# A change to a kernel

A Trainium2 kernel in raw Bass. Each change is traced through the code before it is run; then its result is given, and at the end why.

## The inputs

From the reference program:

~~~python
D_MODEL = 1024
BATCH = 1
SEQ = 512
DEPTH = 1
HG_HEADS = 4
HG_DIM = 128
HG_WIDTH = HG_HEADS * HG_DIM
HG_CHUNK = 64
AT_HEADS = 8
AT_KV_GROUPS = 2
AT_HEAD_DIM = 64
AT_WIDTH = AT_HEADS * AT_HEAD_DIM
AT_KV_WIDTH = AT_KV_GROUPS * AT_HEAD_DIM
Q_LORA = 256
IDX_HEADS = 8
IDX_DIM = 64
TOPK_MAX = 256
Q_BLOCK = 128
REL_BUCKETS = 32
REL_MAX_DIST = 128
D_FF = 4 * D_MODEL
EPS = 1e-6
IN_WIDTHS = (HG_WIDTH, HG_WIDTH, HG_WIDTH, HG_WIDTH,
             Q_LORA, AT_KV_WIDTH, AT_KV_WIDTH,
             IDX_DIM, IDX_HEADS,
             D_MODEL, D_MODEL)
IN_COLS = sum(IN_WIDTHS)
kernel_name = "hybrid_hgrn2_dsa_gated_block"
_drawn_inputs = setup_inputs
def setup_inputs(seed: int = 0) -> dict:
    key = jax.random.key(seed)
    ks = jax.random.split(key, 20)
    f32 = jnp.float32
    def w(k, shape, fan_in):
        return jax.random.normal(k, shape, f32) * (fan_in ** -0.5)
    def gain(k, shape):
        return 1.0 + 0.02 * jax.random.normal(k, shape, f32)
    return {
        "x": jax.random.normal(ks[0], (BATCH, SEQ, D_MODEL), f32),
        "attn_norm_g": gain(ks[1], (DEPTH, D_MODEL)),
        "w_in": w(ks[2], (DEPTH, D_MODEL, IN_COLS), D_MODEL),
        "hgrn_lb_logits": jax.random.normal(ks[3], (DEPTH + 1, HG_WIDTH), f32),
        "hgrn_norm_g": gain(ks[4], (DEPTH, HG_WIDTH)),
        "w_up_hgrn": w(ks[5], (DEPTH, HG_WIDTH, D_MODEL), HG_WIDTH),
        "q_norm_g": gain(ks[6], (DEPTH, Q_LORA)),
        "w_uq": w(ks[7], (DEPTH, Q_LORA, AT_WIDTH), Q_LORA),
        "w_iq": w(ks[8], (DEPTH, Q_LORA, IDX_HEADS * IDX_DIM), Q_LORA),
        "idx_k_norm_g": gain(ks[9], (DEPTH, IDX_DIM)),
        "idx_k_norm_b": 0.02 * jax.random.normal(ks[10], (DEPTH, IDX_DIM), f32),
        "rel_bias": 0.5 * jax.random.normal(ks[11], (REL_BUCKETS, AT_HEADS), f32),
        "w_up_attn": w(ks[12], (DEPTH, AT_WIDTH, D_MODEL), AT_WIDTH),
        "w_o": w(ks[13], (DEPTH, D_MODEL, D_MODEL), D_MODEL),
        "mlp_norm_g": gain(ks[14], (DEPTH, D_MODEL)),
        "w_mlp_in": w(ks[15], (DEPTH, D_MODEL, D_FF), D_MODEL),
        "w_mlp_out": w(ks[16], (DEPTH, D_FF, D_MODEL), D_FF),
        "final_norm_g": gain(ks[17], (D_MODEL,)),
    }
def setup_inputs(seed=0):
    import zlib
    import numpy as np
    out = dict(_drawn_inputs(seed))
    spreads = {}
    factors = {'hgrn_norm_g': 8.0,
     'q_norm_g': 6.429,
     'idx_k_norm_g': 6.682,
     'idx_k_norm_b': 7.197,
     'mlp_norm_g': 3.286,
     'final_norm_g': 2.863}
    for name, (base, spread) in spreads.items():
        noise = np.random.default_rng([zlib.crc32(name.encode()), seed]).standard_normal(out[name].shape)
        drawn = base * np.exp(spread * noise) if base else spread * noise
        out[name] = __import__('jax').numpy.asarray(drawn.astype(out[name].dtype))
    for name, factor in factors.items():
        out[name] = (out[name] * factor).astype(out[name].dtype)
    return out
~~~

## The kernel

This version passes the check below. Parts that the changes do not touch are left out, as marked.

~~~python
from contextlib import ExitStack
import numpy as np
import concourse.bass as bass
from concourse import mybir
F32 = mybir.dt.float32
F32R = mybir.dt.float32r
I32 = mybir.dt.int32
ALU = mybir.AluOpType
ACT = mybir.ActivationFunctionType
AX = mybir.AxisListType
P = 128
T = 512
D = 1024
NT = T // P
KD_ = D // P
# ... lines 16 to 19 left out
AH, DH = 8, 64
GR = 2
QL = 256
IH = 8
TOPK = 128
BUCKETS = 32
F = 4 * D
# ... lines 27 to 30 left out
SLAB = 1024
SLOTS = 4
AHEAD = 3
PLAN = ([("hf", j) for j in range(4)] + [("hq", j) for j in range(4)] + [("c0", j) for j in range(4)]
        + [("c1", 0)] + [("hi", j) for j in range(4)] + [("iq", 0)]
        + [("hg", j) for j in range(4)] + [("uq", 0)] + [("ga", j) for j in range(8)] + [("ua", j) for j in range(4)]
        + [("gb", j) for j in range(8)] + [("ub", j) for j in range(4)] + [("wo", j) for j in range(8)])
NPLAN = len(PLAN)
FB = 512
NFB = F // FB
PER_FB = 8
NSLAB = NPLAN + NFB * PER_FB
AT_SLAB = {k: n for n, k in reversed(list(enumerate(PLAN)))}
K_IDENT, K_MASK, K_RESET, K_CAUSAL = 0, P, P + LEVELS * 64, P + LEVELS * 64 + T
K_FLIP = K_CAUSAL + P
# ... lines 46 to 51 stand in the diff
def build(nc, x, slabs, vecs, consts, onehot, rel_bias, final_g, out):
    with ExitStack() as ctx:
        at = [0]
        base = 16512
        def place(name, off_kb, cols, dt=F32, rows=P):
            return nc.alloc_sbuf_tensor_at(name, [rows, cols], dt, offset=base + int(off_kb * 1024))
        def sem(name):
            return ctx.enter_context(nc.semaphore(name))
        raw = [place(f"raw{s}", 4 * s, SLAB) for s in range(SLOTS)]
        whi = [place(f"whi{s}", 16 + 4 * s, SLAB, F32R) for s in range(SLOTS)]
        wlo = [place(f"wlo{s}", 32 + 4 * s, SLAB, F32R) for s in range(SLOTS)]
        hTh = place("hTh", 48, KD_ * T, F32R)
        hTl = place("hTl", 64, KD_ * T, F32R)
# ... lines 65 to 108 left out
        thb = place("thb", 153, KD_ * T)
        mxh = place("mxh", 88, KD_ * T, F32R)
        mxl = place("mxl", 129, KD_ * T, F32R)
        y = place("y", 153, NT * D)
        ys = place("ys", 113, NT * D)
# ... lines 114 to 120 stand in the diff
        ssq, rsq = small[:, 8:12], small[:, 12:16]
        mv, rik = small[:, 16:24], small[:, 24:28]
        wix = small[:, 28:60]
# ... lines 124 to 134 left out
        ssg, r2y = small[:, 242:246], small[:, 246:250]
        ident = cst[:, K_IDENT:K_IDENT + P]
        reset = cst[:, K_RESET:K_RESET + T]
        causal = cst[:, K_CAUSAL:K_CAUSAL + P]
        flip = cst[:, K_FLIP:K_FLIP + P]
# ... lines 140 to 145 stand in the diff
        const_in, fg_in, y_in, out_done = sem("const_in"), sem("fg_in"), sem("y_in"), sem("out_done")
        ident_in, vec_in = sem("ident_in"), sem("vec_in")
        x_in = [sem(f"x_in{t}") for t in range(NT)]
        names = ("sq_done rs_done xn_done hTh_done cqn_done kd_done stat_done mv_done ikn_done wix_done "
                 "cqh_done acc_done causal_done max_done rep_done am_done lbd_done lbs_done lb_done ghg_done "
# ... lines 151 to 157 stand in the diff
        uses = [0] * 8
        def take(b):
            uses[b] += 1
            return b, uses[b] - 1
        tiles = {}
        for n, (kind, j) in enumerate(PLAN):
            if kind in ("c0", "hi", "hg") and j == 0 or kind == "wo" and j % 4 == 0:
                tiles[n] = [None] * NT
            elif kind in ("c0", "hi", "hg", "wo"):
                tiles[n] = n - 1 if isinstance(tiles[n - 1], list) else tiles[n - 1]
            elif kind == "c1":
                tiles[n] = "side"
            elif kind in ("hf", "hq", "ga", "gb"):
# ... lines 171 to 187 left out
        PRO = 1
        tiles = {n: v if v == "side" else [(b, u + PRO) for b, u in v] for n, v in tiles.items()}
# ... lines 190 to 197 left out
        n_hq, n_hi, n_hg, n_ga, n_ua, n_gb, n_ub, n_wo = (
# ... lines 199 to 221 left out
        L_DIAG = 2
# ... lines 223 to 256 left out
        for n in range(NPLAN):
            if n == n_c1:
                c1_bank = nextb()
            for s in side[n]:
# ... lines 261 to 266 left out
                elif s[0] == "top":
# ... lines 268 to 271 left out
        mlp_bank = [(b, PRO + proj_use[b] if b < 4 else uses[b]) for b in range(8)]
        assert len({PRO + v for v in proj_use}) == 1
        MLP_K = [4, 0, 5, 6, 7, 1, 2, 3]
        MB = PRO + proj_use[0] + 1
        MB2 = [uses[4 + t] + 1 for t in range(NT)]
        by_count, seen = {}, 0
        for n, (kind, j) in enumerate(PLAN):
            if kind in ("c0", "hi", "hg", "wo") and j % 4 != 3:
# ... lines 280 to 303 stand in the diff
        SC_OFF = [0, 128, 384, 768]
        def sc_of(i):
            return sc[:, SC_OFF[i]:SC_OFF[i] + W_of(i)]
# ... lines 307 to 310 left out
        def slab_view(t, s, kt):
            return t[s][:, :].rearrange("p (k c) -> p k c", k=kt)
        hTh3 = hTh[:, :].rearrange("p (k t) -> p k t", k=KD_)
        hTl3 = hTl[:, :].rearrange("p (k t) -> p k t", k=KD_)
        cqh3 = cqh[:, :].rearrange("p (k t) -> p k t", k=2)
        cql3 = cql[:, :].rearrange("p (k t) -> p k t", k=2)
        oah3 = oah[:, :].rearrange("p (k t) -> p k t", k=HG)
        oal3 = oal[:, :].rearrange("p (k t) -> p k t", k=HG)
        obh3 = obh[:, :].rearrange("p (k t) -> p k t", k=4)
# ... lines 320 to 325 stand in the diff
        kd5 = kd[:, :].rearrange("p (t g u d) -> p t g u d", t=NT, g=GR, u=2)
        ikn4 = ikn[:, :].rearrange("p (t u d) -> p t u d", t=NT, u=2)
        iks3 = iks[:, :].rearrange("p (t c) -> p t c", t=NT)
# ... lines 329 to 332 left out
        y3 = y[:, :].rearrange("p (t c) -> p t c", t=NT)
        ys3 = ys[:, :].rearrange("p (t c) -> p t c", t=NT)
        xs3 = xs[:, :].rearrange("p (t c) -> p t c", t=NT)
        tha3 = tha[:, :].rearrange("p (m t) -> p m t", m=KD_)
        thb3 = thb[:, :].rearrange("p (m t) -> p m t", m=KD_)
# ... lines 338 to 350 left out
        @block.sync
        def _(sp):
            sp.dma_start(ident, consts[:, K_IDENT:K_IDENT + P]).then_inc(ident_in, 16)
# ... lines 354 to 366 stand in the diff
            sp.dma_start(oneh[:, :], onehot).then_inc(const_in, 16)
            sp.dma_start(rb[:, :], rel_bias).then_inc(const_in, 16)
            for n in range(SLOTS, NPLAN):
                load(n)
                if n == n_hf + 8:
                    for b, u in BK["bias_rows",]:
                        sp.wait_ge(free[b], u + 1)
# ... lines 374 to 382 stand in the diff
                sp.dma_start(out_t[t][:, c], ys3[:, t, c]).then_inc(out_done, 16)
            sp.wait_ge(out_done, 16 * len(parts_out))
        @block.gpsimd
        def _(pool):
            pg = [0]
            def chain(ins):
                pg[0] += 1
                ins.then_inc(S["pool_step"], 1)
                pool.wait_ge(S["pool_step"], pg[0])
            def rsqrt_mean(dst, src, n, width):
                chain(pool.tensor_scalar(dst, src, 1.0 / width, EPS, ALU.mult, ALU.add))
# ... lines 394 to 399 left out
            def do_side(s):
                if s[0] == "prep":
                    pool.wait_ge(S["sq_done"], SQ_CQ + NT)
                    rsqrt_mean(rsq, ssq, NT, QL).then_inc(S["rq_done"], 1)
                    for g in range(GR):
                        src = c03[:, :, QL + DH * g:QL + DH * g + DH].unsqueeze(2).to_broadcast([P, NT, 2, DH])
                        pool.tensor_copy(kd5[:, :, g], src).then_inc(S["kd_done"], 1)
                    pool.wait_ge(S["mv_done"], NT)
                    mv3 = mv.rearrange("p (t c) -> p t c", c=2)
                    rsqrt_mean(rik, mv3[:, :, 1], NT, 1).then_inc(S["rik_done"], 1)
# ... lines 410 to 420 left out
                if s[0] == "attn" and s[1] < NU:
                    u = s[1]
                    i, h = units[u]
                    if u == 0:
# ... lines 425 to 427 left out
                        pool.wait_ge(full[b], n_ + 1)
# ... lines 429 to 435 left out
                    if far:
                        pool.tensor_scalar(bm[u % 2][:, 0:far], sc_of(i)[:, 0:far], bt3[:, h, 0:1], None, ALU.add)
                    pool.tensor_tensor(bm[u % 2][:, far:w], bt3[:, h, WIN - (w - far):WIN], sc_of(i)[:, far:w],
                                       ALU.add).then_inc(S["bm_done"], 1)
# ... lines 440 to 448 stand in the diff
                chain(pool.tensor_tensor(ssf[:, c], ssf[:, c], ssg[:, c], ALU.add))
# ... lines 450 to 461 stand in the diff
            squares = [0]
            def square(src, width, acc):
# ... lines 464 to 466 left out
                act.activation(junk[:, 0:width], src, ACT.Square, accum_out=acc).then_inc(S["sq_done"], 1)
# ... lines 468 to 470 left out
            hi(0)
            act.wait_ge(vec_in, 16)
            for k in range(KD_):
                act.wait_ge(full[k], 1)
# ... lines 475 to 480 left out
            def copy_out(dst, bu, signal, **kw):
                wait_full(bu)
                act.activation(dst, bank[bu[0]][:, :], kw.pop("func", ACT.Copy), **kw).then_inc(S[signal], 1)
            def evict(n):
# ... lines 485 to 502 left out
                if kind in ("iq", "uq"):
                    dst, w, scale, signal = ((iqs_h, TI, 1.0, "iqh_done") if kind == "iq" else
# ... lines 505 to 543 left out
            def do_side(s):
# ... lines 545 to 604 left out
                if k == "bt":
                    wait_full(BK["out", NT - 1][0])
                    act.wait_ge(S["scr_done"], 16)
                    src = bass.AP(tensor=scratch.tensor, offset=0, ap=[[1, P], [BT_LEN, AH], [1, WIN]])
# ... lines 609 to 620 left out
                if k == "attn":
                    u = s[1]
                    bq, btp, bv = BK[s]
                    if btp is not None:
# ... lines 625 to 629 left out
                        act.activation(et[v % 2][:, 0:W_of(i)], bank[6][:, 0:W_of(i)],
                                       ACT.Copy).then_inc(free[6], 1)
# ... lines 632 to 640 left out
            for n in range(NPLAN):
                hi(n + AHEAD)
# ... lines 643 to 648 left out
            for k in MLP_K:
                copy_out(hTh3[:, k, :], mlp_bank[k], "hTh_done", scale=vec[:, V_MLP + k:V_MLP + k + 1])
            for t in range(NT):
# ... lines 652 to 678 stand in the diff
                dve.wait_ge(full[bu[0]], bu[1] + 1)
            for t in range(NT):
                dve.wait_ge(S["rs_done"], t + 1)
                dve.tensor_scalar(xs3[:, t, :], xs3[:, t, :], rsx[:, t:t + 1], None,
                                  ALU.mult).then_inc(S["xn_done"], 1)
            lo(0)
            dve.wait_ge(vec_in, 16)
            dve.tensor_tensor(lbd, vec[:, V_LB0:V_LB0 + 4], vec[:, V_LB1:V_LB1 + 4],
                              ALU.subtract).then_inc(S["lbd_done"], 1)
            dve.tensor_scalar(ghg, vec[:, V_HG:V_HG + 4], 0.5, None, ALU.mult).then_inc(S["ghg_done"], 1)
            def lo_scaled(dst, bu, scale, hi_ap, hi_sem, val):
                dve.wait_ge(S[hi_sem], val)
                dve.scalar_tensor_tensor(out=dst, in0=bank[bu[0]][:, :], scalar=scale, in1=hi_ap.bitcast(F32),
                                         op0=ALU.mult, op1=ALU.subtract).then_inc(free[bu[0]], 1)
# ... lines 693 to 696 left out
            dve.tensor_scalar(oml, lb, -1.0, 1.0, ALU.mult, ALU.add).then_inc(S["lb_done"], 1)
            lo(2)
            def evict(n):
                kind, j = PLAN[n]
                if kind == "hf":
# ... lines 702 to 705 left out
                    dve.tensor_scalar(f, f, oml[:, j:j + 1], lb[:, j:j + 1], ALU.mult, ALU.add).then_inc(S["f_done"], 1)
# ... lines 707 to 709 left out
                    dst, w, scale, hi_sem = ((iqs_h, TI, 1.0, "iqh_done") if kind == "iq" else
                                             (aqs_h, T, DH ** -0.5, "aqh_done"))
# ... lines 712 to 752 left out
                if kind == "wo" and j % 4 == 3:
                    half = j // 4
                    if half == 0:
                        dve.wait_ge(y_in, 16)
                    for t, (b, u) in enumerate(tiles[n]):
                        wait_full((b, u))
                        yy = y3[:, t, half * 512:(half + 1) * 512]
                        dve.scalar_tensor_tensor(out=yy, in0=bank[b][:, :], scalar=0.5, in1=yy,
                                                 op0=ALU.mult, op1=ALU.add).then_inc(free[b], 1)
            def do_side(s):
# ... lines 763 to 799 left out
                if k == "index":
# ... lines 801 to 804 left out
                    r_ = rel[u % 2][:, 0:W_of(i)]
# ... lines 806 to 811 left out
                if k == "top":
                    _, tiles_, r_ = s
# ... lines 814 to 836 left out
                if k == "diff":
                    l = s[1]
                    B, H = 2 << l, 1 << l
# ... lines 840 to 847 left out
                if k == "mul":
                    l = s[1]
                    B, H = 2 << l, 1 << l
# ... lines 851 to 860 left out
                if k == "put":
                    l = s[1]
                    B, H = 2 << l, 1 << l
# ... lines 864 to 867 left out
                    for q, bu in enumerate(BK["mul", l]):
                        if l:
                            last = BK["diag",] if l == L_DIAG + 1 else BK["mul", l - 1]
# ... lines 871 to 874 left out
                        src = bank[bu[0]][:, :].rearrange("p (u n h) -> p u n h", u=8, h=H)
# ... lines 876 to 926 left out
                if k == "attn":
# ... lines 928 to 938 left out
                    if bv is not None:
# ... lines 940 to 947 left out
                        dve.tensor_scalar(ob3[:, i, h * DH:(h + 1) * DH], bank[7][:, 0:DH], resum[:, v % 2:v % 2 + 1],
                                          None, ALU.mult).then_inc(free[7], 1)
                if k == "obT":
                    for q in range(4):
                        b, u = BK[s][q]
                        dve.wait_ge(S["obh_done"], q + 1)
                        dve.tensor_tensor(obl3[:, q, :], bank[b][:, :], obh3[:, q, :].bitcast(F32),
                                          ALU.subtract).then_inc(free[b], 1)
            for n in range(NPLAN):
                first = [s for s in side[n] if s[0] in ("mul", "put")]
# ... lines 958 to 962 left out
                for s in side[n]:
                    if s not in first:
# ... lines 965 to 967 left out
            for q, k in enumerate(MLP_K):
                lo_scaled(hTl3[:, k, :], mlp_bank[k], vec[:, V_MLP + k:V_MLP + k + 1], hTh3[:, k, :], "hTh_done",
                          KD_ + q + 1)
            def final(t):
                dve.wait_ge(S["rf_done"], t + 1)
# ... lines 973 to 1010 stand in the diff
            def wait_free(bu):
                if bu[1]:
                    pe.wait_ge(free[bu[0]], bu[1])
            def three(dst, lh, ll, rh, rl, start, stop):
                pe.matmul(dst, lh, rh, start=start, stop=False)
                pe.matmul(dst, lh, rl, start=False, stop=False)
                return pe.matmul(dst, ll, rh, start=False, stop=stop)
            def transposes(dst_bu, srcs):
                wait_free(dst_bu)
                for q, src in enumerate(srcs):
                    last = pe.transpose(bank[dst_bu[0]][:, q * P:(q + 1) * P], src, ident)
                last.then_inc(full[dst_bu[0]], 1)
            pe.wait_ge(ident_in, 16)
            for t in range(NT):
                pe.wait_ge(S["xn_done"], t + 1)
                for k in range(KD_):
                    ins = pe.transpose(bank[k][:, t * P:(t + 1) * P], xs3[:, t, k * P:(k + 1) * P], ident)
                    if t == NT - 1:
                        ins.then_inc(full[k], 1)
            def token_slab(n, hi_, lo_, ts, k0, first, last):
                s = n % SLOTS
                wh, wl = slab_view(whi, s, 2), slab_view(wlo, s, 2)
# ... lines 1033 to 1052 left out
            def mms(n):
# ... lines 1054 to 1058 left out
                elif kind == "c1":
                    b, u = c1_bank
                    wait_free(c1_bank)
                    wh = whi[s][:, 0:KD_ * (DH + IH)].rearrange("p (k c) -> p k c", k=KD_)
                    wl = wlo[s][:, 0:KD_ * (DH + IH)].rearrange("p (k c) -> p k c", k=KD_)
# ... lines 1064 to 1087 left out
            def do_side(s):
# ... lines 1089 to 1124 left out
                if k == "mul":
                    l = s[1]
                    B, H = 2 << l, 1 << l
# ... lines 1128 to 1191 left out
                if k == "attn":
# ... lines 1193 to 1213 left out
                    if bv is not None:
# ... lines 1215 to 1224 left out
                        ins.then_inc(full[7], 1)
# ... lines 1226 to 1229 left out
            for n in range(NPLAN):
# ... lines 1231 to 1233 left out
            for k in MLP_K[0:5]:
                wait_free(mlp_bank[k])
            for t in range(NT):
                b, u = tiles[n_wo + 7][t]
                pe.wait_ge(free[b], u + 1)
                for k in MLP_K[0:5]:
                    ins = pe.transpose(bank[k][:, t * P:(t + 1) * P], y3[:, t, k * P:(k + 1) * P], ident)
                    if t == NT - 1:
# ... lines 1242 to 1279 stand in the diff
    k[:, K_IDENT:K_IDENT + P] = np.eye(P)
    for l in range(LEVELS):
        half, width = 1 << l, 2 << l
        t = np.arange(P)
        right = t[t % width >= half]
        same = (p[:, None] // width == right[None, :] // width) & (p[:, None] % width < half)
# ... lines 1286 to 1296 left out
def kernel(x, attn_norm_g, w_in, hgrn_lb_logits, hgrn_norm_g, w_up_hgrn, q_norm_g, w_uq, w_iq, idx_k_norm_g,
# ... lines 1298 to 1300 left out
    A = np.ascontiguousarray
# ... lines 1302 to 1318 left out
        elif kind in by_feature:
# ... lines 1320 to 1322 left out
        elif kind in ("iq", "uq"):
            parts.append(iq if kind == "iq" else uq)
        elif kind in ("ua", "ub"):
# ... lines 1326 to 1331 left out
    slabs = A(np.stack([slab(w) for w in parts]))
# ... lines 1333 to 1335 left out
    two = lambda v: np.concatenate([np.asarray(v)[0]] * 2).reshape(1, P).T
# ... lines 1337 to 1347 left out
~~~

## The check

Each version is built for the chip and then run in the instruction-level simulator with its race detector on. The run must end, and the outputs must be finite and agree with the reference within bounds. A version can fail by a data race, a semaphore race, a deadlock, NaN or inf, wrong values, a read of memory that it has not written, or a refusal by the build. The simulator fills memory that was never written with NaN and refuses most reads of bytes that still belong to an earlier tile.

## Change 1, to the kernel above

~~~diff
--- before.py
+++ after.py
@@ -46,6 +46,7 @@
 K_COLS = K_FLIP + P
 V_ATTN, V_MLP, V_Q, V_HG, V_LB0, V_LB1, V_IKG, V_IKB = 0, 8, 16, 18, 22, 26, 30, 31
 V_COLS = 32
+PRODUCTS = (1, 7, 4, 5, 6, 3, 2)
 WIN = 2 * P
 TI = T - P
 BT_LEN = P + WIN
@@ -114,7 +115,15 @@
         hh = place("hh", 169, 4 * T, F32R)
         hl = place("hl", 177, 4 * T, F32R)
         rt = [place(f"rt{i}", 185 + 2 * i, T) for i in range(2)]
-        hv = [place(f"hv{i}", 189 + 2 * i, T) for i in range(2)]
+        hv = place("hv", 136, 4 * T)
+        br = {"11": place("br11", 88, SLAB), "12": place("br12", 92, SLAB),
+              "21": place("br21", 96, SLAB), "22": place("br22", 100, SLAB)}
+        acc = {p: place(f"acc{p}", 104 + 4 * i, SLAB) for i, p in enumerate((1, 4, 5, 6, 3))}
+        wt1, wt2 = place("wt1", 145, SLAB), place("wt2", 149, SLAB)
+        wt4 = place("wt4", 203.5, SLAB)
+        sa, sb, sx = place("sa", 189, T), place("sb", 191, T), place("sx", 197.5, T)
+        ah = [place(f"ah{i}", 169 + 2 * i if i < 4 else 116 + 2 * i, T, F32R) for i in range(7)]
+        al = [place(f"al{i}", 177 + 2 * i if i < 4 else 122 + 2 * i, T, F32R) for i in range(7)]
         fg = place("fg", 193, D)
         junk = place("junk", 203.5, 1024)
         ssx, rsx = small[:, 0:4], small[:, 4:8]
@@ -140,6 +149,7 @@
         bank = [ctx.enter_context(nc.psum_tensor(f"bank{b}", [P, 512], F32)) for b in range(8)]
         scratch = nc.dram_tensor("bias_rows", [AH, BT_LEN], F32).ap()
         raw_in = [sem(f"raw_in{s}") for s in range(SLOTS)]
+        br_in = {k: sem(f"br_in{k}") for k in br}
         hi_done, lo_done, slab_used = sem("hi_done"), sem("lo_done"), sem("slab_used")
         full = [sem(f"full{b}") for b in range(8)]
         free = [sem(f"free{b}") for b in range(8)]
@@ -151,7 +161,8 @@
                  "f_done k_done ln_done scan_done th_done diff_done ex_done xm_done a_zero d0_done d1_done "
                  "e1_done qd_done kk_done ro_done on_done oah_done scr_done bt_in bm_done e_done "
                  "rsum_done obh_done mix_done mxh_done mxl_done hv_done hh_done hl_done fin_done rq_done "
-                 "rik_done ry_done rf_done pool_step iqh_done aqh_done kdh_done ikh_done ikl_done")
+                 "rik_done ry_done rf_done pool_step acc_zero wt_done s_done ah_done al_done mix1_done mix2_done "
+                 "mix3_done ymix_done mix4_done mix5_done iqh_done aqh_done kdh_done ikh_done ikl_done")
         S = {n: sem(n) for n in names.split()}
         SQ_X, SQ_CQ, SQ_HG, SQ_Y, SQ_F = 0, NT, 2 * NT, 2 * NT + 4 * HG, 3 * NT + 4 * HG
         side = {n: [] for n in range(NPLAN)}
@@ -280,24 +291,28 @@
                 seen += 1
                 by_count[n] = seen
         BY_COUNT = seen
-        def used_up(n, it=None):
-            if it is not None:
-                m = n - NPLAN
-                if m in (4, 6):
-                    return slab_used, it * 2 + (BY_COUNT + m // 2 - 1)
-                if m == 5:
-                    return full[7], it + (MB2[3] + 1)
-                if m in (-1, 7):
-                    return full[3], it * 2 + (MB if m == -1 else MB + 2)
-                return full[m], it * 2 + (MB + 1)
+        def used_up(n):
             if n in by_count:
                 return slab_used, by_count[n]
             b, u = c1_bank if tiles[n] == "side" else tiles[n][-1]
             return full[b], u + 1
-        def loop_blocks(eng, body):
-            with eng.Fori(0, NFB - 1, 1) as it:
-                body(it, False)
-            body(NFB - 1, True)
+        NST = NFB - 1
+        WPB = 4 + len(PRODUCTS)
+        PBANKS = ((0, 1), (4, 5), (2, 3), (0, 1), (2, 3), (0, 1), (6, 7))
+        KEPT = (1, 6)
+        USE_B = [4, 4, 3, 3]
+        def in_use(m, it):
+            return it * USE_B[m] + MB
+        def out_use(p, q, it):
+            b = PBANKS[p][q]
+            return it * USE_B[b] + (MB + {0: 1, 3: 2, 5: 3, 2: 1, 4: 2}[p])
+        def product_full(p, q, it):
+            b = PBANKS[p][q]
+            return full[b], it + (MB2[b - 4] + 1) if p in KEPT else out_use(p, q, it) + 1
+        def loop_blocks(eng, body, last):
+            with eng.Fori(0, NST, 1) as it:
+                body(it)
+            last(NST)
         OUT_PARTS = [[slice(0, D)]] * (NT - 1) + [[slice(0, D // 2), slice(D // 2, D)]]
         def W_of(i):
             return (i + 1) * P
@@ -320,6 +335,15 @@
         obl3 = obl[:, :].rearrange("p (k t) -> p k t", k=4)
         mxh3 = mxh[:, :].rearrange("p (k t) -> p k t", k=KD_)
         mxl3 = mxl[:, :].rearrange("p (k t) -> p k t", k=KD_)
+        hv3 = hv[:, :].rearrange("p (k t) -> p k t", k=4)
+        def a_part(r, c):
+            return hv3[:, 2 * c:2 * c + 2, 256 * r:256 * r + 256]
+        def two(t):
+            return t[:, :].rearrange("p (k t) -> p k t", k=2)
+        a_src = [a_part(0, 0), two(sa), a_part(1, 1), two(sb), two(sx), two(sa), a_part(0, 1)]
+        w_src = [br["11"], br["12"], wt4, wt1, wt2, br["22"], br["21"]]
+        w_last = [br["11"], br["21"], br["12"], br["22"]]
+        w_last_in = ["11", "21", "12", "22"]
         hh3 = hh[:, :].rearrange("p (k t) -> p k t", k=4)
         hl3 = hl[:, :].rearrange("p (k t) -> p k t", k=4)
         c03 = c0s[:, :].rearrange("p (t c) -> p t c", t=NT)
@@ -354,13 +378,17 @@
             for t in range(NT):
                 sp.dma_start(xs3[:, t, :], x_t[t]).then_inc(x_in[t], 16)
             sp.dma_start(vec[:, :], vecs).then_inc(vec_in, 16)
-            def load(n, dyn=None):
+            def load(n):
                 s = n % SLOTS
                 if n >= SLOTS:
-                    sp.wait_ge(lo_done, n - SLOTS + 1 if dyn is None else dyn * PER_FB + (n - SLOTS + 1))
-                sp.dma_start(raw[s][:, :], slabs[n] if dyn is None else
-                             slabs[bass.ds(dyn * PER_FB + n, 1), :, :].rearrange("a p c -> (a p) c")
-                             ).then_inc(raw_in[s], 16)
+                    sp.wait_ge(lo_done, n - SLOTS + 1)
+                sp.dma_start(raw[s][:, :], slabs[n]).then_inc(raw_in[s], 16)
+            def mlp_slab(m, it):
+                return slabs[bass.ds(it * PER_FB + (NPLAN + m), 1), :, :].rearrange("a p c -> (a p) c")
+            def load_out(it):
+                for k, m, after in (("11", 4, WPB - 3), ("12", 6, WPB - 5), ("22", 7, WPB - 1), ("21", 5, WPB)):
+                    sp.wait_ge(lo_done, it * WPB + (NPLAN - WPB + after))
+                    sp.dma_start(br[k][:, :], mlp_slab(m, it)).then_inc(br_in[k], 16)
             for n in range(SLOTS):
                 load(n)
             sp.dma_start(cst[:, P:K_COLS], consts[:, P:K_COLS]).then_inc(const_in, 16)
@@ -374,9 +402,17 @@
                     sp.dma_start(scratch, rbias[:, :]).then_inc(S["scr_done"], 16)
             sp.wait_ge(S["mxl_done"], KD_)
             sp.dma_start(fg[:, :], final_g.partition_broadcast(P)).then_inc(fg_in, 16)
-            with sp.Fori(0, NFB, 1) as it:
-                for m in range(PER_FB):
-                    load(NPLAN + m, it)
+            for m in range(4):
+                load(NPLAN + m)
+            b, u = tiles[n_wo + 7][-1]
+            sp.wait_ge(full[b], u + 1)
+            with sp.Fori(0, NST, 1) as it:
+                load_out(it)
+                for m in range(4):
+                    sp.wait_ge(lo_done, it * WPB + (NPLAN + m + 1))
+                    sp.dma_start(raw[(NPLAN + m) % SLOTS][:, :], mlp_slab(m, it + 1)
+                                 ).then_inc(raw_in[(NPLAN + m) % SLOTS], 16)
+            load_out(NST)
             parts_out = [(t, c) for t in range(NT) for c in OUT_PARTS[t]]
             for q, (t, c) in enumerate(parts_out):
                 sp.wait_ge(S["fin_done"], q + 1)
@@ -440,9 +476,52 @@
             for n in range(NPLAN):
                 for s in side[n]:
                     do_side(s)
+            b, u = tiles[n_ub + 3][-1]
+            pool.wait_ge(full[b], u + 1)
+            for p in acc:
+                pool.memset(acc[p][:, :], 0.0).then_inc(S["acc_zero"], 1)
             pool.wait_ge(S["sq_done"], SQ_Y + NT)
             chain(rsqrt_mean(rsy, ssy, NT, D))
             pool.tensor_tensor(r2y, rsy, rsy, ALU.mult).then_inc(S["ry_done"], 1)
+            def block_(it):
+                def arrived(k):
+                    pool.wait_ge(br_in[k], it * 16 + 16)
+                def stepped(signal, val):
+                    pool.wait_ge(S[signal], it * 4 + val)
+                arrived("11")
+                arrived("12")
+                pool.tensor_tensor(wt1[:, :], br["12"][:, :], br["11"][:, :], ALU.subtract).then_inc(S["wt_done"], 1)
+                arrived("22")
+                stepped("wt_done", 1)
+                pool.tensor_tensor(br["12"][:, :], br["22"][:, :], br["12"][:, :], ALU.subtract).then_inc(S["wt_done"], 1)
+                stepped("hv_done", 2)
+                pool.tensor_tensor(two(sa), a_part(0, 0), a_part(1, 0), ALU.subtract).then_inc(S["s_done"], 1)
+                stepped("wt_done", 2)
+                pool.tensor_tensor(wt2[:, :], br["22"][:, :], wt1[:, :], ALU.subtract).then_inc(S["wt_done"], 1)
+                arrived("21")
+                stepped("wt_done", 3)
+                pool.tensor_tensor(wt4[:, :], wt2[:, :], br["21"][:, :], ALU.subtract).then_inc(S["wt_done"], 1)
+                stepped("hv_done", 4)
+                pool.tensor_tensor(two(sb), a_part(1, 0), a_part(1, 1), ALU.add).then_inc(S["s_done"], 1)
+                stepped("s_done", 2)
+                pool.tensor_tensor(two(sx), two(sb), a_part(0, 0), ALU.subtract).then_inc(S["s_done"], 1)
+                stepped("s_done", 3)
+                pool.wait_ge(S["al_done"], it * 7 + 2)
+                pool.tensor_tensor(two(sa), a_part(0, 1), two(sx), ALU.subtract).then_inc(S["s_done"], 1)
+            def last_(it):
+                for q in range(2):
+                    pool.wait_ge(free[q], out_use(5, q, NST - 1) + 1)
+                    pool.wait_ge(free[2 + q], out_use(4, q, NST - 1) + 1)
+                pool.tensor_tensor(acc[6][:, :], acc[6][:, :], acc[1][:, :], ALU.add).then_inc(S["mix1_done"], 1)
+                pool.tensor_tensor(acc[3][:, :], acc[3][:, :], acc[5][:, :], ALU.add).then_inc(S["mix2_done"], 1)
+                pool.wait_ge(S["mix1_done"], 1)
+                pool.wait_ge(S["mix2_done"], 1)
+                pool.tensor_tensor(acc[3][:, :], acc[3][:, :], acc[6][:, :], ALU.add).then_inc(S["mix3_done"], 1)
+                for q in range(2):
+                    pool.wait_ge(free[4 + q], MB2[q] + 1)
+                pool.tensor_tensor(acc[4][:, :], wt1[:, :], acc[4][:, :], ALU.subtract).then_inc(S["mix4_done"], 1)
+                pool.tensor_tensor(acc[5][:, :], wt1[:, :], acc[5][:, :], ALU.add).then_inc(S["mix5_done"], 1)
+            loop_blocks(pool, block_, last_)
             for t in range(NT):
                 pool.wait_ge(S["sq_done"], SQ_F + NT + t + 1)
                 c = slice(t, t + 1)
@@ -450,12 +529,11 @@
                 rsqrt_mean(rsf[:, c], ssf[:, c], 1, D).then_inc(S["rf_done"], 1)
         @block.scalar
         def _(act):
-            def hi(n, it=None):
+            def hi(n):
                 s = n % SLOTS
-                arrived = 16 * (n // SLOTS + 1)
-                act.wait_ge(raw_in[s], arrived if it is None else it * (16 * PER_FB // SLOTS) + arrived)
+                act.wait_ge(raw_in[s], 16 * (n // SLOTS + 1))
                 if n >= SLOTS:
-                    act.wait_ge(*used_up(n - SLOTS, it))
+                    act.wait_ge(*used_up(n - SLOTS))
                 act.copy(whi[s][:, :], raw[s][:, :]).then_inc(hi_done, 1)
             def wait_full(bu):
                 act.wait_ge(full[bu[0]], bu[1] + 1)
@@ -652,27 +730,82 @@
                 b, u = tiles[n_wo + 7][t]
                 act.wait_ge(free[b], u + 1)
                 square(y3[:, t, :], D, ssy[:, t:t + 1])
-            def block_(it, last):
-                for m in range(PER_FB):
-                    if not (last and m + AHEAD >= PER_FB):
-                        hi(NPLAN + m + AHEAD, it)
-                    if m < 4:
-                        act.wait_ge(full[m], it * 2 + (MB + 1))
-                        act.activation(rt[m % 2][:, :], bank[m][:, :], ACT.Relu).then_inc(free[m], 1)
-                        act.wait_ge(S["hv_done"], it * 4 + (m + 1))
-                        act.activation(hh3[:, m, :], hv[m % 2][:, :], ACT.Copy).then_inc(S["hh_done"], 1)
-            loop_blocks(act, block_)
+            def hi_in(m, it):
+                s = (NPLAN + m) % SLOTS
+                act.wait_ge(raw_in[s], it * 16 + 16 * ((NPLAN + m) // SLOTS + 1))
+                act.copy(whi[s][:, :], raw[s][:, :]).then_inc(hi_done, 1)
+            def hi_out(k, it):
+                s = (NPLAN + 4 + k) % SLOTS
+                act.copy(whi[s][:, :], w_src[k][:, :]).then_inc(hi_done, 1)
+            def relu(m, it):
+                act.wait_ge(full[m], in_use(m, it) + 1)
+                if m >= 2:
+                    act.wait_ge(S["hv_done"], it * 4 + (m - 1))
+                act.activation(rt[m % 2][:, :], bank[m][:, :], ACT.Relu).then_inc(free[m], 1)
+            def a_hi(k, it, signal, val):
+                act.wait_ge(S[signal], it * 4 + val)
+                act.activation(two(ah[k]), a_src[k], ACT.Copy).then_inc(S["ah_done"], 1)
+            def block_(it):
+                act.wait_ge(full[7], it + MB2[3])
+                hi_in(3, it)
+                relu(0, it)
+                act.wait_ge(br_in["11"], it * 16 + 16)
+                hi_out(0, it)
+                relu(1, it)
+                act.wait_ge(S["wt_done"], it * 4 + 2)
+                hi_out(1, it)
+                a_hi(0, it, "hv_done", 2)
+                relu(2, it)
+                act.wait_ge(S["wt_done"], it * 4 + 4)
+                hi_out(2, it)
+                a_hi(1, it, "s_done", 1)
+                relu(3, it)
+                hi_out(3, it)
+                a_hi(2, it, "hv_done", 4)
+                act.wait_ge(*product_full(0, 1, it))
+                hi_out(4, it)
+                a_hi(3, it, "s_done", 2)
+                act.wait_ge(*product_full(1, 1, it))
+                hi_out(5, it)
+                a_hi(4, it, "s_done", 3)
+                act.wait_ge(*product_full(2, 1, it))
+                hi_out(6, it)
+                a_hi(5, it, "s_done", 4)
+                a_hi(6, it, "hv_done", 4)
+                act.wait_ge(*product_full(4, 1, it))
+                hi_in(0, it + 1)
+                act.wait_ge(*product_full(5, 1, it))
+                hi_in(1, it + 1)
+                act.wait_ge(*product_full(6, 1, it))
+                hi_in(2, it + 1)
+            def last_(it):
+                for m in range(4):
+                    if m == 0:
+                        hi_in(3, it)
+                    else:
+                        act.wait_ge(full[m - 1], in_use(m - 1, it) + 1)
+                        k = m - 1
+                        act.wait_ge(br_in[w_last_in[k]], it * 16 + 16)
+                        s = (NPLAN + 4 + k) % SLOTS
+                        act.copy(whi[s][:, :], w_last[k][:, :]).then_inc(hi_done, 1)
+                    relu(m, it)
+                    act.wait_ge(S["hv_done"], it * 4 + (m + 1))
+                    act.activation(hh3[:, m, :], hv3[:, m, :], ACT.Copy).then_inc(S["hh_done"], 1)
+                act.wait_ge(br_in[w_last_in[3]], it * 16 + 16)
+                s = (NPLAN + 7) % SLOTS
+                act.copy(whi[s][:, :], w_last[3][:, :]).then_inc(hi_done, 1)
+            loop_blocks(act, block_, last_)
             for t in range(NT):
-                act.wait_ge(free[4 + t], MB2[t] + NFB)
+                act.wait_ge(free[4 + t], MB2[t] + 2)
                 square(y3[:, t, 0:512], 512, ssf[:, t:t + 1])
             for t in range(NT):
-                act.wait_ge(free[t], MB + 2 * NFB)
+                act.wait_ge(free[t], in_use(t, NST) + 2)
                 square(y3[:, t, 512:D], 512, ssg[:, t:t + 1])
         @block.vector
         def _(dve):
-            def lo(n, it=None):
+            def lo(n):
                 s = n % SLOTS
-                dve.wait_ge(hi_done, n + 1 if it is None else it * PER_FB + (n + 1))
+                dve.wait_ge(hi_done, n + 1)
                 dve.tensor_tensor(wlo[s][:, :], raw[s][:, :], whi[s][:, :].bitcast(F32),
                                   ALU.subtract).then_inc(lo_done, 1)
             def wait_full(bu):
@@ -973,38 +1106,110 @@
                 for c in OUT_PARTS[t]:
                     dve.scalar_tensor_tensor(out=ys3[:, t, c], in0=y3[:, t, c], scalar=rsf[:, t:t + 1], in1=fg[:, c],
                                              op0=ALU.mult, op1=ALU.mult).then_inc(S["fin_done"], 1)
-            def block_(it, last):
-                for m in range(PER_FB):
-                    if not (last and m + AHEAD >= PER_FB):
-                        lo(NPLAN + m + AHEAD, it)
-                    if m < 4:
-                        dve.wait_ge(free[m], it * 2 + (MB + 1))
-                        if m:
-                            dve.wait_ge(S["hl_done"], it * 4 + m)
-                        dve.tensor_tensor(hv[m % 2][:, :], rt[m % 2][:, :], rt[m % 2][:, :],
-                                          ALU.mult).then_inc(S["hv_done"], 1)
-                        dve.wait_ge(S["hh_done"], it * 4 + (m + 1))
-                        dve.tensor_tensor(hl3[:, m, :], hv[m % 2][:, :], hh3[:, m, :].bitcast(F32),
-                                          ALU.subtract).then_inc(S["hl_done"], 1)
-                    if m in (5, 7):
-                        half = (m - 5) // 2
+            def lo_op(q, src, it):
+                s = (NPLAN + q) % SLOTS
+                dve.wait_ge(hi_done, it * WPB + (NPLAN + q + 1))
+                dve.tensor_tensor(wlo[s][:, :], src[:, :], whi[s][:, :].bitcast(F32), ALU.subtract).then_inc(lo_done, 1)
+            def lo_in(m, it):
+                lo_op(m, raw[(NPLAN + m) % SLOTS], it)
+            def lo_out(k, it):
+                lo_op(4 + k, w_src[k], it)
+            def square_relu(m, it):
+                dve.wait_ge(free[m], in_use(m, it) + 1)
+                r_ = rt[m % 2][:, :]
+                dve.tensor_tensor(hv3[:, m, :], r_, r_, ALU.mult).then_inc(S["hv_done"], 1)
+            def a_lo(k, it):
+                dve.wait_ge(S["ah_done"], it * 7 + (k + 1))
+                dve.tensor_tensor(two(al[k]), a_src[k], two(ah[k]).bitcast(F32), ALU.subtract).then_inc(S["al_done"], 1)
+            def gather(p, it):
+                for q in range(2):
+                    b = PBANKS[p][q]
+                    dve.wait_ge(*product_full(p, q, it))
+                    a_ = acc[PRODUCTS[p]][:, q * T:(q + 1) * T]
+                    dve.tensor_tensor(a_, bank[b][:, :], a_, ALU.add).then_inc(free[b], 1)
+            def block_(it):
+                lo_in(3, it)
+                square_relu(0, it)
+                lo_out(0, it)
+                square_relu(1, it)
+                lo_out(1, it)
+                a_lo(0, it)
+                square_relu(2, it)
+                lo_out(2, it)
+                a_lo(1, it)
+                square_relu(3, it)
+                lo_out(3, it)
+                a_lo(2, it)
+                gather(0, it)
+                a_lo(3, it)
+                lo_out(4, it)
+                a_lo(4, it)
+                lo_out(5, it)
+                gather(2, it)
+                a_lo(5, it)
+                a_lo(6, it)
+                lo_out(6, it)
+                gather(3, it)
+                gather(4, it)
+                lo_in(0, it + 1)
+                gather(5, it)
+                lo_in(1, it + 1)
+                lo_in(2, it + 1)
+            def add_y(t, half, src):
+                yy = y3[:, t, half * 512:(half + 1) * 512]
+                return dve.scalar_tensor_tensor(out=yy, in0=src, scalar=r2y[:, t:t + 1], in1=yy, op0=ALU.mult, op1=ALU.add)
+            def last_(it):
+                def w_lo(k):
+                    lo_op(4 + k, w_last[k], it)
+                def h_lo(m):
+                    dve.wait_ge(S["hh_done"], m + 1)
+                    dve.tensor_tensor(hl3[:, m, :], hv3[:, m, :], hh3[:, m, :].bitcast(F32),
+                                      ALU.subtract).then_inc(S["hl_done"], 1)
+                lo_in(3, it)
+                dve.wait_ge(S["ry_done"], 1)
+                for q in range(2):
+                    dve.wait_ge(*product_full(6, q, NST - 1))
+                    add_y(q, 0, bank[6 + q][:, :]).then_inc(free[6 + q], 1)
+                    dve.wait_ge(free[6 + q], MB2[2 + q] + 1)
+                    add_y(q, 0, acc[1][:, q * T:(q + 1) * T]).then_inc(S["ymix_done"], 1)
+                dve.wait_ge(S["mix1_done"], 1)
+                for q in range(2):
+                    dve.wait_ge(*product_full(1, q, NST - 1))
+                    dve.tensor_tensor(wt1[:, q * T:(q + 1) * T], bank[4 + q][:, :], acc[6][:, q * T:(q + 1) * T],
+                                      ALU.add).then_inc(free[4 + q], 1)
+                square_relu(0, it)
+                h_lo(0)
+                w_lo(0)
+                square_relu(1, it)
+                h_lo(1)
+                w_lo(1)
+                dve.wait_ge(S["mix3_done"], 1)
+                for q in range(2):
+                    add_y(q, 1, acc[3][:, q * T:(q + 1) * T]).then_inc(S["ymix_done"], 1)
+                square_relu(2, it)
+                h_lo(2)
+                w_lo(2)
+                for signal, half, p in (("mix4_done", 0, 4), ("mix5_done", 1, 5)):
+                    dve.wait_ge(S[signal], 1)
+                    for q in range(2):
+                        add_y(2 + q, half, acc[p][:, q * T:(q + 1) * T]).then_inc(S["ymix_done"], 1)
+                square_relu(3, it)
+                h_lo(3)
+                w_lo(3)
+                dve.wait_ge(S["ymix_done"], 8)
+                for half in range(2):
+                    for t in range(NT):
                         if half == 0:
-                            dve.wait_ge(S["hl_done"], it * 4 + 4)
-                        for t in range(NT):
-                            if half == 0:
-                                b = 4 + t
-                                dve.wait_ge(full[b], it + (MB2[t] + 1))
-                            else:
-                                b = t
-                                dve.wait_ge(full[b], it * 2 + (MB + 2))
-                            yy = y3[:, t, half * 512:(half + 1) * 512]
-                            dve.scalar_tensor_tensor(out=yy, in0=bank[b][:, :], scalar=r2y[:, t:t + 1], in1=yy,
-                                                     op0=ALU.mult, op1=ALU.add).then_inc(free[b], 1)
-                            if last and half == 1 and t:
-                                final(t - 1)
-            dve.wait_ge(S["ry_done"], 1)
+                            b = 4 + t
+                            dve.wait_ge(full[b], MB2[t] + NST + 1)
+                        else:
+                            b = t
+                            dve.wait_ge(full[b], in_use(t, it) + 2)
+                        add_y(t, half, bank[b][:, :]).then_inc(free[b], 1)
+                        if half == 1 and t:
+                            final(t - 1)
             dve.wait_ge(fg_in, 16)
-            loop_blocks(dve, block_)
+            loop_blocks(dve, block_, last_)
             final(NT - 1)
         @block.tensor
         def _(pe):
@@ -1242,38 +1447,62 @@
                         ins.then_inc(full[k], 1)
             for k in MLP_K[5:8]:
                 transposes(mlp_bank[k], [y3[:, t, k * P:(k + 1) * P] for t in range(NT)])
-            def block_(it, last):
-                for m in range(PER_FB):
-                    n = NPLAN + m
-                    s = n % SLOTS
-                    pe.wait_ge(lo_done, it * PER_FB + (n + 1))
-                    if m < 4:
-                        wh, wl = slab_view(whi, s, KD_), slab_view(wlo, s, KD_)
-                        pe.wait_ge(free[m], it * 2 + MB)
-                        for q, k in enumerate(MLP_K):
-                            if m == 0:
-                                pe.wait_ge(free[k], mlp_bank[k][1] + 1)
-                            ins = three(bank[m][:, :], wh[:, k, :], wl[:, k, :], hTh3[:, k, :], hTl3[:, k, :],
-                                        q == 0, q == KD_ - 1)
-                        ins.then_inc(full[m], 1)
-                    else:
-                        wh, wl = slab_view(whi, s, 2), slab_view(wlo, s, 2)
-                        first, k0 = m % 2 == 0, 2 * (m % 2)
-                        for t in range(NT):
-                            for kk in range(2):
-                                k = k0 + kk
-                                if m < 6 and t == 0:
-                                    pe.wait_ge(S["hl_done"], it * 4 + (k + 1))
-                                b = 4 + t if m < 6 else t
-                                if first and kk == 0:
-                                    pe.wait_ge(free[b], it + MB2[t] if m < 6 else it * 2 + (MB + 1))
-                                ins = three(bank[b][:, :], hh3[:, k, t * P:(t + 1) * P], hl3[:, k, t * P:(t + 1) * P],
-                                            wh[:, kk, :], wl[:, kk, :], first and kk == 0, k == 3)
-                                if k == 3:
-                                    ins.then_inc(full[b], 1)
-                        if first:
-                            ins.then_inc(slab_used, 1)
-            loop_blocks(pe, block_)
+            def hidden(m, it):
+                s = (NPLAN + m) % SLOTS
+                wh, wl = slab_view(whi, s, KD_), slab_view(wlo, s, KD_)
+                pe.wait_ge(lo_done, it * WPB + (NPLAN + m + 1))
+                pe.wait_ge(free[m], in_use(m, it))
+                for q, k in enumerate(MLP_K):
+                    if m == 0:
+                        pe.wait_ge(free[k], mlp_bank[k][1] + 1)
+                    ins = three(bank[m][:, :], wh[:, k, :], wl[:, k, :], hTh3[:, k, :], hTl3[:, k, :],
+                                q == 0, q == KD_ - 1)
+                ins.then_inc(full[m], 1)
+            def block_(it, begin=False, end=False):
+                for m in range(4):
+                    hidden(m, it)
+                for p in range(len(PRODUCTS)):
+                    s = (NPLAN + 4 + p) % SLOTS
+                    wh, wl = slab_view(whi, s, 2), slab_view(wlo, s, 2)
+                    kept = p in KEPT
+                    pe.wait_ge(lo_done, it * WPB + (NPLAN + 4 + p + 1))
+                    pe.wait_ge(S["al_done"], it * 7 + (p + 1))
+                    for q in range(2):
+                        b = PBANKS[p][q]
+                        if not kept:
+                            pe.wait_ge(free[b], out_use(p, q, it))
+                        elif begin:
+                            pe.wait_ge(free[b], MB2[b - 4])
+                        for kk in range(2):
+                            ins = three(bank[b][:, :], two(ah[p])[:, kk, q * P:(q + 1) * P],
+                                        two(al[p])[:, kk, q * P:(q + 1) * P], wh[:, kk, :], wl[:, kk, :],
+                                        (begin or not kept) and kk == 0, (end or not kept) and kk == 1)
+                        ins.then_inc(full[b], 1)
+            def last_(it):
+                for m in range(4):
+                    hidden(m, it)
+                for m in range(4, PER_FB):
+                    s = (NPLAN + m) % SLOTS
+                    wh, wl = slab_view(whi, s, 2), slab_view(wlo, s, 2)
+                    first, k0 = m % 2 == 0, 2 * (m % 2)
+                    pe.wait_ge(lo_done, it * WPB + (NPLAN + m + 1))
+                    for t in range(NT):
+                        b = 4 + t if m < 6 else t
+                        for kk in range(2):
+                            k = k0 + kk
+                            if m < 6 and t == 0:
+                                pe.wait_ge(S["hl_done"], k + 1)
+                            if first and kk == 0:
+                                pe.wait_ge(free[b], MB2[t] + 1 if m < 6 else in_use(t, it) + 1)
+                            ins = three(bank[b][:, :], hh3[:, k, t * P:(t + 1) * P], hl3[:, k, t * P:(t + 1) * P],
+                                        wh[:, kk, :], wl[:, kk, :], first and kk == 0, k == 3)
+                            if k == 3:
+                                ins.then_inc(full[b], 1)
+            block_(0, begin=True)
+            with pe.Fori(1, NST - 1, 1) as it:
+                block_(it)
+            block_(NST - 1, end=True)
+            last_(NST)
 def constants():
     p = np.arange(P)
     k = np.zeros((P, K_COLS), np.float32)
~~~

### Trace

1. Hunks in order.
 - `PRODUCTS` names seven Winograd products.
 - Placement: one `hv` at 136; `br` at 88–104; `acc` at 104–124; `wt1`, `wt2` at 145–153; `wt4` at 203.5; `sa`, `sb` at 189–193; `sx` at 197.5; `ah`, `al` over 169–185 and 124–136.
 - Semaphores: `br_in`, and twelve new names.
 - Counts: `in_use`, `out_use`, `product_full`; `loop_blocks` takes a separate `last`.
 - Views: `a_src`, `w_src`, `w_last`.
 - SP: `load_out`, plus reloads of raw for `it + 1`.
 - Pool: memset of `acc`, the sums of A and W, the final mixes.
 - Scalar, vector, tensor: seven products per block for blocks 0..6, and a plain block 7.

2. Is the algebra right? `a_part(r, c)` takes token half r and hidden half c. Slabs 4, 5, 6, 7 are W11, W21, W12, W22, from `k0 = 2 * (m % 2)` and the column half by m. Pool forms T1 = W12−W11 (`wt1`), T3 = W22−W12 (over `br["12"]`), T2 = W22−T1, T4 = T2−W21; S3 = A11−A21, S1 = A21+A22, S2 = S1−A11, S4 = A12−S2. The pairs are A11·W11, S3·T3, A22·T4, S1·T1, S2·T2, S4·W22, A12·W21, matching `(1, 7, 4, 5, 6, 3, 2)`. At the end C11 = P1+P2; acc6 = P1+P6; acc3 = P3+P5+acc6 = C12; `wt1` = P7+acc6; acc4 = wt1−P4 = C21; acc5 = wt1+P5 = C22. Tiles q and 2+q and the halves agree. Signs hold.

3. Do the bank counts fit? Banks 0 and 1 serve hidden, p0, p3, p5 (four frees); banks 2 and 3 serve hidden, p2, p4 (three). `USE_B = [4, 4, 3, 3]` and offsets 1, 2, 3 and 1, 2 match. Banks 4–7 are started at `begin`, never read until block 6, and gain one `full` per block: `it + MB2 + 1`, up to MB2+7. In block 7, `MB2[t] + 1` follows one free, `full` is MB2+8, and the scalar wait `MB2[t] + 2` follows the second free. `first_mm` of other products never touches banks 4–7, so the zero-region rule of the Trainium skill's PSUM page leaves the kept sums alone.

4. Do weight slots collide? NPLAN = 55. Hidden slabs take slots 3, 0, 1, 2; p0..p6 take 3, 0, 1, 2, 3, 0, 1. `hi_out(0)` to `hi_out(3)` each follow the relu of the hidden slab in that slot. `hi_out(4)`, `(5)`, `(6)` wait for p0, p1, p2. Next, `hi_in(0)`, `(1)`, `(2)` wait for p4, p5, p6, and `hi_in(3)` (slot 2, last p3) comes behind p6 by `act.wait_ge(full[7], it + MB2[3])`. In the last block the slots are released by full[0], full[1], full[2] and relu(3).

5. Are loads ordered against readers? The vector engine does 11 `lo` per block, starting at 58. For block 1 the load of "11" needs lo_done 63, which is `lo_out(3)` of block 0 (59 is in3, 60 is out0). `wt1` exists by then, so pool has read `br["11"]`. "12" needs 61, `lo_out(1)`; "22" needs 65, `lo_out(5)`; "21" needs 66, `lo_out(6)`. Each count covers its last reader, pool's included. For block 0 they are 52, 50, 54, 55, and `sp.wait_ge(full[b], u + 1)` protects mxh. Raw: slot 2 gets load 58 as its fifteenth, 240, as `hi_in(3, 0)` asks; each block adds 16. `load_out(7)` needs at most 132, while the loop ends at 135.

6. Can pool overwrite what others read? `wt1` for the next block comes after `arrived("11")`, so after `lo_out(3)`; `wt2` after "22", so after `lo_out(4)`. `sa` becomes S4 only at `al_done` it*7+2, after `a_lo(1)`, which followed `a_hi(1)`. `sa` of the next block waits hv_done 2, behind hidden 0, hence behind p6 and `al_done` 7. The GPSIMD page warns that consecutive Pool instructions do not order its cores; each chained sum has a `stepped` on its producer, and the mixes wait `mix1_done` and `mix2_done`.

7. `acc_zero` is never waited on. Does `gather(0)` see zeros? Pool issues the memsets, then chained arithmetic with its own waits, then `wt1`. The scalar engine waits wt_done 2 before `hi_out(1)`, and vector waits its `hi_done` before `lo_out(1)`, ahead of `gather(0)`. Each Q7 core takes up an instruction after finishing its share of the earlier one, so completion of a later op on all cores covers the memset. The zeros are there.

8. Does a vector read-after-write lack a wait? acc1 next block: `gather(0)` frees bank 0, PE waits for it in p3, and `gather(3)` waits for p3. acc4 and acc6 come back through hidden 2 and 3. `a_lo` on hv waits `ah_done`, which followed `hv_done`. In the last block the second `add_y` waits `free[6 + q]`, and `ymix_done` reaches 2+2+4 = 8 before the plain adds.

9. Is there a cycle? Scalar at p0 full has already issued `hi_out(3)` and `a_hi(2)`. p0 needs only `al_done` 1 and lo q4. p1 needs `lo_out(1)` and `a_lo(1)`, both earlier. p3 needs `gather(0)`, p4 needs `gather(2)`, p5 needs `gather(3)`; vector issues each before it waits on the product. Pool needs hv_done 2 before `wt_done` 3, and vector reaches square 1 before `lo_out(2)`. The last block alternates: copy of W11 follows hh 0, and `w_lo(0)` follows `h_lo(0)`. pool's mix4 waits the frees that vector issues before square 0. No cycle appears.

10. Overlaps in space: hv 136–144, wt1 from 145, y from 153, ah6 128–130, al4 130–132, al6 134–136, all distinct. wt4 ends at 16512 + 207.5·1024 = 228992 bytes, below 229376. wt4 shares junk: first written after pool's wait `SQ_Y + NT`, and the final squares come after the products. ys (113–129) covers acc5, acc6, acc3, ah4–ah6; `final` runs after `ymix_done` 8 and after the PE is past p6. `hh`/`hl` reuse ah0–3 and al0–3 after p6 full. What lies under 104–124, 145–153 and 197.5–199.5 earlier is in left-out lines.

11. Are the operands legal? Pool reads only SBUF, since P7 reaches it through `wt1`. `gather` and `add_y` take one PSUM input. Matmul operands are 128×128 and 128×512 with F32R tiles written by copies and subtractions.

12. No fault follows from the printed lines. The riskiest new access is the memset of `acc` over old SBUF while ub is being evicted; `pool.wait_ge(full[b], u + 1)` closes it against PE reads, and any other reader is unseen. For the acc reads, `act.wait_ge(S["wt_done"], it * 4 + 2)` closes it. The forecast is a pass.

Verdict before the run: it passes the check (chance of passing: 82 in 100).

### Result

The version passed the check. It also gave the right result on a Trainium2 chip.

## Why change 1 passed

A near version failed with a data race:

~~~text
RaceCondition: Single-core race (core 0)
READ(y_116) without proper synchronization with prior op WRITE(y_116) which is DVE instruction #740, but this READ is only synchronized with DVE instructions through #731.
Prior Instruction I-2773 : DVE TensorScalarPtr wait:S[full6]>=59 out=[dt.float32@y_116_set:[[4096, 128], [1, 512]]] in=[dt.float32@bank6_set:[[512, 128], [1, 512]], dt.float32@small_65_set+246:[[256, 128], [1, 1]], dt.float32@y_116_set:[[4096, 128], [1, 512]]] op0=AluOpType.mult reverse0=False op1=AluOpType.add reverse1=False apply_transpose=False is_tensor_scalar_addr=False is_scalar_tensor_tensor=True is_tensor_tensor_scan=False negate_second_output=False  update:S[free6]++1
[cut]
~~~

From that version to this one:

~~~diff
--- before.py
+++ after.py
@@ -163,5 +163,5 @@
                  "rsum_done obh_done mix_done mxh_done mxl_done hv_done hh_done hl_done fin_done rq_done "
                  "rik_done ry_done rf_done pool_step acc_zero wt_done s_done ah_done al_done mix1_done mix2_done "
-                 "mix3_done mix4_done mix5_done iqh_done aqh_done kdh_done ikh_done ikl_done")
+                 "mix3_done ymix_done mix4_done mix5_done iqh_done aqh_done kdh_done ikh_done ikl_done")
         S = {n: sem(n) for n in names.split()}
         SQ_X, SQ_CQ, SQ_HG, SQ_Y, SQ_F = 0, NT, 2 * NT, 2 * NT + 4 * HG, 3 * NT + 4 * HG
@@ -1171,5 +1171,6 @@
                     dve.wait_ge(*product_full(6, q, NST - 1))
                     add_y(q, 0, bank[6 + q][:, :]).then_inc(free[6 + q], 1)
-                    add_y(q, 0, acc[1][:, q * T:(q + 1) * T])
+                    dve.wait_ge(free[6 + q], MB2[2 + q] + 1)
+                    add_y(q, 0, acc[1][:, q * T:(q + 1) * T]).then_inc(S["ymix_done"], 1)
                 dve.wait_ge(S["mix1_done"], 1)
                 for q in range(2):
@@ -1185,5 +1186,5 @@
                 dve.wait_ge(S["mix3_done"], 1)
                 for q in range(2):
-                    add_y(q, 1, acc[3][:, q * T:(q + 1) * T])
+                    add_y(q, 1, acc[3][:, q * T:(q + 1) * T]).then_inc(S["ymix_done"], 1)
                 square_relu(2, it)
                 h_lo(2)
@@ -1192,8 +1193,9 @@
                     dve.wait_ge(S[signal], 1)
                     for q in range(2):
-                        add_y(2 + q, half, acc[p][:, q * T:(q + 1) * T])
+                        add_y(2 + q, half, acc[p][:, q * T:(q + 1) * T]).then_inc(S["ymix_done"], 1)
                 square_relu(3, it)
                 h_lo(3)
                 w_lo(3)
+                dve.wait_ge(S["ymix_done"], 8)
                 for half in range(2):
                     for t in range(NT):
~~~

The place most likely to break is the last block, where vector adds several terms into the same bytes of `y3`. For tiles 0 and 1, `add_y(q, 0, bank[6 + q][:, :])` is followed at once by `add_y(q, 0, acc[1]...)`, which reads what the first wrote. The wait between them, `dve.wait_ge(free[6 + q], MB2[2 + q] + 1)`, is met by the first add's own increment.

The near version lacks that wait. Its message names the write: vector #740, `bank6` into `y`, waiting `full6` at 59, which is `6 + MB2[2] + 1`, so MB2[2] is 52, and updating `free6`. The reader is cut off; likely it is the `acc[1]` add just behind, known to be synchronized only through #731.

The later plain adds read the same tiles again. `ymix_done` counts 2 + 2 + 4 = 8 adds, and `dve.wait_ge(S["ymix_done"], 8)` stands before them; the near version had neither.

The rule comes from the message and the Trainium skill's VectorE page: queue order and the DRAIN do not make a same-engine read-after-write safe. That page measured stale reads on trn2 for consecutive vector operations. The near version on a chip is not run.

The trace in hindsight. Step 8 decided it: it found the `free[6 + q]` wait and counted `ymix_done` to 8.

False: step 1, "twelve new names"; the diff adds eleven. Step 3, "never read until block 6"; `last_(NST)`, block 7, reads banks 4–7 first, after block 6's products. Step 9, "p0 needs only al_done 1 and lo q4"; p0 is not kept, so it also waits `free[b]` at `out_use(0, q, it)`, met by relu 0 and 1, and the no-cycle finding stands.

Step 10 left earlier contents of some regions to left-out lines. Step 7 rests on the GPSIMD page's account of a core's share. The passes settle that the build, the simulator and the chip run gave no fault there.

To carry over. When a change makes vector add several terms in turn into one SBUF tile, check that before each add vector has a wait from which the completion of the earlier add to those bytes follows (on that add's own increment, or through PE as for acc1 in step 8), or an explicit drain, since queue order alone does not protect the read.
